# A change to a kernel

A Trainium2 kernel in raw Bass. Each change is traced through the code before it is run; then its result is given, and at the end why.

## The inputs

From the reference program:

~~~python
D_MODEL = 1024
BATCH = 1
SEQ = 512
DEPTH = 1
CHUNK = 64
D_MIX = D_MODEL
ATTN_HEADS = 8
ATTN_KV_HEADS = 2
HEAD_DIM = 64
ATTN_GROUP = ATTN_HEADS // ATTN_KV_HEADS
WINDOW = 128
WIN_CHUNKS = WINDOW // CHUNK
BAND = (WIN_CHUNKS + 1) * CHUNK
D_ATTN = ATTN_HEADS * HEAD_DIM
D_KV = ATTN_KV_HEADS * HEAD_DIM
POOL_WINDOWS = (2, 4, 8, 16)
POOL_GROUPS = len(POOL_WINDOWS)
D_POOL = D_MIX - D_ATTN
POOL_GROUP_DIM = D_POOL // POOL_GROUPS
D_IN = D_ATTN + 2 * D_KV + D_POOL
REL_BUCKETS = 32
REL_MAX_DIST = 128
PEER_KEYS = 128
PEER_EXPERTS = PEER_KEYS * PEER_KEYS
PEER_HEADS = 8
PEER_TOPK = 16
PEER_QDIM = 256
PEER_HALF = PEER_QDIM // 2
PEER_TOKEN_BLOCK = 128
EPS = 1e-6
NEG_INF = -1e30
DEPTH_2 = 2
GRID_W = 64
CTX_LEN = 256
N_MIXERS = 4
NORM_EPS = 1e-6
ROPE_THETA = 10000.0
BLOCK = 128
NEG_INF_2 = -1e30
DIFF_HEADS = D_MODEL // (2 * HEAD_DIM)
DIFF_V_DIM = 2 * HEAD_DIM
DIFF_QK_WIDTH = 2 * DIFF_HEADS * HEAD_DIM
DIFF_V_WIDTH = DIFF_HEADS * DIFF_V_DIM
def setup_inputs(seed=0):
    out = dict(first_inputs(seed))
    for name, value in second_inputs(seed + 1).items():
        if name != "x":
            out[name + "_2"] = value
    return out
def setup_inputs(seed=0):
    import zlib
    import numpy as np
    out = dict(_drawn_inputs(seed))
    spreads = {}
    factors = {'norm1_g': 4.196,
     'q_norm_g': 8.0,
     'k_norm_g': 8.0,
     'attn_sinks': 8.0,
     'pool_scale': 4.859,
     'norm2_g': 49.881,
     'norm2_2': 10.149,
     'diff_q_norm_2': 8.0,
     'diff_k_norm_2': 8.0,
     'diff_lam_q1_2': 64.0,
     'diff_lam_k1_2': 64.0,
     'diff_lam_q2_2': 200.0,
     'diff_lam_k2_2': 8.0,
     'diff_subln_2': 40.296,
     'rel_bias': 3.129,
     'sc_w_in_2': 3.597,
     'sc_conv_w_2': 3.606,
     'sc_w_out_2': 3.606}
    for name, (base, spread) in spreads.items():
        noise = np.random.default_rng([zlib.crc32(name.encode()), seed]).standard_normal(out[name].shape)
        drawn = base * np.exp(spread * noise) if base else spread * noise
        out[name] = jnp.asarray(drawn.astype(out[name].dtype))
    for name, factor in factors.items():
        out[name] = (out[name] * factor).astype(out[name].dtype)
    return out
~~~

## The kernel

This version passes the check below. Parts that the changes do not touch are left out, as marked.

~~~python
from contextlib import ExitStack
import numpy as np
import concourse.bass as bass
from concourse import mybir
F32 = mybir.dt.float32
F32R = mybir.dt.float32r
I32 = mybir.dt.int32
U32 = mybir.dt.uint32
ACT = mybir.ActivationFunctionType
ALU = mybir.AluOpType
AX_X = mybir.AxisListType.X
P = 128
D = 1024
DC = D // P
# ... lines 15 to 20 left out
EPS = 1e-6
LOW = -1e30
LOWEST = -3.4e38
HEADS = 8
BAND = 256
REL = 384
POOL_WINDOWS = (2, 4, 8, 16)
PEER_HEADS = 8
TOPK = 16
SLOTS = PEER_HEADS * TOPK
FF_TILES = 2816 // P
LAM_INIT = 0.2
BIG = 3.3e38
DOWN = 2.0 ** -14
U_WIN = 0
U_WOUT = U_WIN + 10
U_WQ = U_WOUT + DC
U_PEER = U_WQ + 2 * PEER_HEADS
GROUP = P // 2
GROUPS = P // GROUP
U_VALUES = U_PEER + P
U_DIFF = U_PEER + 2 * P
U_WO = U_DIFF + 3 * DC
FF_UNITS = 3 * FF_TILES
U_FF0 = U_WO + DC
U_SC = U_FF0 + FF_UNITS
U_SCO = U_SC + 3 * DC
U_FF1 = U_SCO + DC
N_UNITS = U_FF1 + FF_UNITS
RING = 8
AHEAD = 5
G = 128
DENSE = T - G
SECTIONS = 12
ADA_SLOTS = 6
ADA_LOW = 59
ADA_LOAD = 54
LOW_FROM = 20
ORDER = (1, 2, 3, 0)
EXP_AT = (5, 20, 35, 52)
SCATTERS = [(1, 0), (1, 1), (1, 2), (2, 0), (1, 3), (2, 1), (1, 4), (2, 2), (1, 5), (3, 0), (2, 3), (3, 1), (1, 6),
            (2, 4), (3, 2), (1, 7), (2, 5), (3, 3), (2, 6), (3, 4), (2, 7), (3, 5), (3, 6), (3, 7)]
SELECT_LOWS = {1: (0, 0, 0, 0), 2: (1, 2, 2, 1), 3: (4, 2, 2, 0), 0: (4, 2, 1, 0)}
JOIN_LOWS = {1: (0, 0, 0, 0, 0, 0, 0), 2: (1, 1, 1, 2, 1, 2, 1), 3: (2, 1, 1, 1, 2, 2, 0)}
ZEROS = 8
ACTS_AT = P - 3
LOADS_AT = P - 2
BURST = 4
# ... lines 69 to 76 stand in the diff
CTX_LOAD = 109
CTX_SQUARE = 112
FINAL = (6, 7, 0, 1, 2, 3, 4, 5)
def columns(widths):
    at, out = 0, {}
    for name, width in widths:
        out[name] = (at, width)
        at += width
    return out, (at + 15) // 16 * 16
PAR, N_PAR = columns([("norm1", 8), ("norm2", 8), ("qg", 1), ("kg", 1), ("pool_scale", 4), ("sinks", 8),
                      ("n1", 16), ("n2", 16), ("dq", 1), ("dk", 1), ("subln", 1), ("ada_b", 96),
                      ("c", 8), ("cc", 8), ("conv", 24), ("lam", 256), ("rel_bias", 8)])
CON, N_CON = columns([("ident", 128), ("blocks", 128), ("ones", 128), ("rot", 128), ("iota", 128),
                      ("one", 1), ("eps", 1), ("epsd", 1), ("inv", 64), ("pair", 4),
                      ("fold", G), ("token", 1)])
CON2, N_CON2 = columns([("onehot", REL), ("band", BAND)])
CONTEXT_STEPS = (0, 1, 4, 6)
HEAD_STEPS = [[("own", n)] + [("ctx", c) for c, at in enumerate(CONTEXT_STEPS) if at == n] for n in range(2 * DC)]
HEAD_ITEMS = [item for step in HEAD_STEPS for item in step]
N_ITEMS = len(HEAD_ITEMS)
def upto(kind, n):
    return HEAD_ITEMS.index((kind, n)) + 1
def build_program(nc, w_units, x_in, ctx_in, params, consts, consts2, trig, pool_w, subkeys, ada_w, out,
                  rel_dram, gate_dram, act_dram, x_dram):
    KB = 1024
    with ExitStack() as ctx:
        size = (nc.sbuf_bytes_remaining - 128) // 64 * 64
        base = (nc.sbuf_base + 63) // 64 * 64
        ctx.enter_context(nc.sbuf_tensor("arena", [P, size // 4], F32, align_bytes=64))
        def at(name, off, shape, dt=F32):
            assert off + int(np.prod(shape[1:])) * 4 <= size, (name, off, size)
            return nc.alloc_sbuf_tensor_at(name, shape, dt, offset=base + int(off))
        sems = {}
        def sem(name):
            if name not in sems:
                sems[name] = ctx.enter_context(nc.semaphore(name))
            return sems[name]
        hi = at("unit_hi", 0, [P, RING, D], F32R)
        lo = at("unit_lo", 32 * KB, [P, RING, D], F32R)
        raw = at("unit_raw", 32 * KB, [P, RING, D])
        stage = at("stage", 64 * KB, [P, 2, BUNCH, T])
        X = 80 * KB
        x = at("x", X, [P, DC, T])
        R0 = X + 16 * KB
        hn_hi = at("hn_hi", R0, [P, DC, T], F32R)
        hn_lo = at("hn_lo", R0 + 16 * KB, [P, DC, T], F32R)
        R1 = R0 + 32 * KB
        mix_hi = at("mix_hi", R1, [P, DC, T], F32R)
# ... lines 125 to 136 left out
        E = [at(f"swa_e{t}", off, [P, HEADS, BAND])
             for t, off in enumerate((72 * KB, R0, R0 + 24 * KB, R0 + 16 * KB))]
        PTs = at("swa_pt", R0 + 8 * KB, [P, 2 * HEADS, P])
        bias = at("swa_bias", 64 * KB, [P, HEADS, BAND])
        swm = [at(f"swa_small{t}", R2 + 28 * KB + 64 + 256 * t, [P, 8, HEADS]) for t in range(TT)]
        ptmp = at("pool_tmp", R1 + 16 * KB, [P, 3, T])
        qT = at("swa_q", R2, [P, 4, T])
        kT = at("swa_k", R2 + 8 * KB, [P, T])
        rcol = at("token_rstd", R2 + 28 * KB, [P, 8])
        vS = at("swa_v", R2 + 10 * KB, [P, TT, P])
        pT = at("pool_p", R2 + 12 * KB, [P, 4, T])
        poolw = at("poolw", R2 + 20 * KB, [P, 4, P])
        con2 = at("con2", R2 + 22 * KB, [P, N_CON2])
        relv = at("relv", R2 + 25 * KB, [HEADS, REL])
        zero = at("zero", R2 + 26 * KB + 512, [P, DENSE])
        assert R2 + 29 * KB + 64 <= NT
        subk = at("subk", R2, [P, 2 * PEER_HEADS, P])
        qh = at("qh", R2 + 8 * KB, [P, 2, T])
        left = at("left", R2 + 12 * KB, [P, TT, P])
        vals = at("vals", R1, [P, TT, 2 * PEER_HEADS, TOPK])
        idx = at("idx", R1 + 4 * KB, [P, TT, 2 * PEER_HEADS, TOPK], U32)
        cand = at("cand", R1 + 8 * KB, [P, PEER_HEADS, TOPK * TOPK])
        cand2 = at("cand2", R1 + 16 * KB, [P, PEER_HEADS, TOPK * TOPK])
        idxF = at("idxF", R1 + 4 * KB, [P, TT, 2 * PEER_HEADS, TOPK])
        best = at("best", R1 + 24 * KB, [P, PEER_HEADS, TOPK])
        pos = at("pos", R1 + 24 * KB + 512, [P, SLOTS], U32)
        posi = at("posi", R1 + 25 * KB, [P, SLOTS], U32)
        posj = at("posj", R1 + 25 * KB + 512, [P, SLOTS], U32)
        iF = at("iF", R1 + 26 * KB, [P, SLOTS])
        jF = at("jF", R1 + 26 * KB + 512, [P, SLOTS])
        dec = at("dec", R2 + 12 * KB, [P, SLOTS, TOPK])
        sel = at("sel", R2 + 4 * KB, [P, TT, 3, SLOTS])
        gsum = at("gate_sums", R2 + 20 * KB, [P, TT - 1, SLOTS])
        gidx = at("gate_at", R2 + 21 * KB + 512, [P, TT - 1, SLOTS], I32)
        gsm = at("gsm", R2 + 23 * KB, [P, 4, PEER_HEADS])
        expert = at("expert", R2 + 23 * KB + 512, [P, SLOTS])
        same = at("same", R2 + 12 * KB, [P, TOPK, SLOTS])
        turned = at("turned", R2 + 24 * KB, [P, DC, 32])
        pick_c = at("pick_c", R2 + 26 * KB, [P, 2, 32])
        csilu = at("csilu", R2 + 27 * KB, [P, 2, DC])
        araw = [at(f"araw{k}", off, [P, D]) for k, off in enumerate(
            (NT, NT + 4 * KB, NT + 8 * KB, R2, R1 + 16 * KB, R1 + 20 * KB))]
        acc = at("ada_sums", R1, [P, 2, 2, D])
        assert R2 + 28 * KB <= NT
        mine = at("mine", R1 + 28 * KB, [P, G])
        row_at = at("row_at", R1 + 28 * KB + 2560, [P, G], I32)
        act_at = at("act_at", R1 + 28 * KB + 3072, [P, G], I32)
        picked = at("picked", R1 + 28 * KB + 3584, [P, G])
# ... lines 185 to 192 stand in the diff
        gel = at("gel", R2 + 16 * KB, [P, 2, T])
        pf = at("pf", R2 + 20 * KB, [P, 2, T])
        pp_hi = at("pp_hi", R1, [P, 2, 4, T], F32R)
        pp_lo = at("pp_lo", R1 + 16 * KB, [P, 2, 4, T], F32R)
        cfirst = at("context_first", R1, [P, DC, TC])
        csq = at("context_squares", R1 + 8 * KB, [P, DC, TC])
        crstd = at("context_rstd", R2 + 28 * KB, [P, TC])
        cnrm = at("context_nrm", R0 + 24 * KB, [P, DC, TC])
        cT = at("cT", 64 * KB, [P, DC, TC])
        cn_hi = at("cn_hi", 72 * KB, [P, DC, TC], F32R)
        cn_lo = at("cn_lo", 64 * KB, [P, DC, TC], F32R)
        Kd = at("Kd", R2, [P, DC, KEYS])
        Vd = [at(f"Vd{h}", (R1 + 16 * KB if h < 5 else R2 + 9 * KB) + 3 * KB * h, [P, KTS, P]) for h in range(HEADS)]
        Qd = at("Qd", R1, [P, DC, T])
        cs = at("cs", X, [P, 2, T])
        nb = at("nb", X + 4 * KB, [P, 4, T])
        rtmp = at("rtmp", X + 12 * KB, [P, T])
        rotg = at("rot_gains", X + 14 * KB, [P, 2, P])
        Ed = [at(f"Ed{k}", off, [P, 2, KEYS]) for k, off in enumerate((X, R0, R0 + 6 * KB))]
        PTd = [at(f"PTd{h}", off, [P, KTS, T]) for h, off in enumerate((R0 + 12 * KB, 68 * KB))]
        ob = at("ob", 64 * KB, [P, T])
        small = R1 + 31 * KB
        stats = at("stats", small, [P, 2, 2, 4])
        lamt = at("lamt", small + 128, [P, 72])
        onorm = at("out_norm", small + 512, [P, 3, HEADS, TT])
        Od = [at(f"Od{h}", (R0 + 24 * KB if h < 4 else R2 + 25 * KB) + 2 * KB * h, [P, T]) for h in range(HEADS)]
        cb = at("cb", R2, [P, 2, T])
        cu = at("cu", R2 + 4 * KB, [P, 2, T + 8])
        yc = at("yc", R2 + 9 * KB, [P, 2, T])
        ps = ctx.enter_context(nc.psum_tensor("ps", [P, 8, 512], F32))
        def pc(name, a=0, n=None):
            o, w = PAR[name]
            return par[:, o + a:o + a + (w - a if n is None else n)]
        def cc(name, a=0, n=None):
            o, w = CON[name]
            return con[:, o + a:o + a + (w - a if n is None else n)]
        ident, blocks, ones, rot, iota = (cc(n) for n in ("ident", "blocks", "ones", "rot", "iota"))
        eps, epsd = cc("eps"), cc("epsd")
        def mod(layer, section):
            s = 6 * layer + section
            return modraw[:, s, 0:8]
        def gain(k):
            return gmod[:, 8 * k:8 * k + 8]
        NORMS = [(x, T, pc("norm1"), None, hn_hi, hn_lo),
                 (x, T, pc("norm2"), None, hn_hi, hn_lo),
                 (x, T, gain(0), mod(0, 0), hn_hi, hn_lo),
                 None,
                 (x, T, gain(2), mod(0, 3), hn_hi, hn_lo),
                 (x, T, gain(3), mod(1, 0), hn_hi, hn_lo),
                 (x, T, gain(4), mod(1, 3), hn_hi, hn_lo)]
        SQUARES_BANK = (7, 7, 7, 7, 7, 0, 7)
        WHOLE = {0: 0, 3: 1, 2: 2, 5: 3}
        SEAM = {1: 0, 4: 1, 6: 2}
        HALVES = (slice(0, T // 2), slice(T // 2, T))
        def turn_bank(m):
            return ps[:, (6 if m < DC else 2) + m % 2, :]
        def band_bank(t):
            four = ps[:, 0:4, :] if t else ps[:, 4:8, :]
            return four.rearrange("p b n -> p (b n)").rearrange("p (h k) -> p h k", h=HEADS)
        def seam_bank(k, j):
            return 6 if k == 6 and j == 0 else j % 2
        def seam_sq(c):
            return ps[:, 2 + c % 2, 0:T // 2]
        def seam_nrm(c):
            return ps[:, 4 + c % 2, 0:T // 2]
        def seam_rstd(h):
            return ps[:, 6, HALVES[h]]
        landed = [sem(f"unit_landed{i}") for i in range(RING)]
        hi_ready, lo_ready, unit_used = sem("hi_ready"), sem("lo_ready"), sem("unit_used")
        value_lo_ready = sem("value_lo_ready")
        mine_at = sem("mine_at")
# ... lines 264 to 270 stand in the diff
        x_loaded, con2_in = [sem(f"x_loaded{c}") for c in range(DC)], sem("con2_in")
        x_done = sem("x_done")
        out_stored = sem("out_stored")
        sq_ready = sem("sq_ready")
        sq_added = sem("sq_added")
        mean_ready = sem("mean_ready")
        rel_mm = sem("rel_mm")
        win_v = sem("win_v")
        win_ev = sem("win_ev")
        win_sq = sem("win_sq")
        win_bs = sem("win_bs")
        hn_ready = sem("hn_ready")
        half_full, half_added = sem("half_full"), sem("half_added")
        half_sq, half_summed = sem("half_sq"), sem("half_summed")
        half_mean, half_std = sem("half_mean"), sem("half_std")
        half_nrm, half_hi, half_ready = sem("half_nrm"), sem("half_hi"), sem("half_ready")
        hn_hi_ready = sem("hn_hi_ready")
        qn_done = sem("qn_done")
        pool_d = sem("pool_d")
        pool_mm = sem("pool_mm")
        pool_done = sem("pool_done")
        swa_lo = sem("swa_lo")
        swa_s = sem("swa_s")
        swa_read = sem("swa_read")
        swa_p = sem("swa_p")
        swa_pt = sem("swa_pt")
        swa_t = sem("swa_t")
        swa_o = sem("swa_o")
        q_ev = sem("q_ev")
        tk_done = sem("tk_done")
        sc_ready = sem("sc_ready")
        subk_in = sem("subk_in")
        gel_done = sem("gel_done")
        p_ready = sem("p_ready")
        y_full = sem("y_full")
        ada_used = sem("ada_used")
        ada_summed = sem("ada_summed")
        ada_turned = sem("ada_turned")
        hd_sq = sem("hd_sq")
        hd_done = sem("hd_done")
        hd_bs = sem("hd_bs")
        hd_turned = sem("hd_turned")
        hd_ev = sem("hd_ev")
        hd_rot = sem("hd_rot")
        v_done, v_ev = sem("v_done"), sem("v_ev")
        at_exp = sem("at_exp")
        at_s = sem("at_s")
        at_p = sem("at_p")
# ... lines 319 to 376 left out
        def _(sp):
            def load_unit(u, per=0, i=None, of=None):
                s = u % RING
                if i is None:
                    if u >= RING:
                        sp.wait_ge(unit_used, u - RING + 1)
                    src = w_units[u if of is None else of]
                else:
                    sp.wait_ge(unit_used, i * per + (u - RING + 1))
                    src = w_units[bass.ds(i * per + u, 1)].rearrange("a p n -> (a p) n")
# ... lines 387 to 414 left out
                             zero[:, :].unsqueeze(1).broadcast_to([P, n, DENSE])).then_inc(zeroed, 16)
            load_range(U_WIN + 17, U_PEER + RING)
            def load_ada(m):
                if m >= ADA_SLOTS:
                    sp.wait_ge(ada_used, m - ADA_SLOTS + 1)
                sp.dma_start(araw[m % ADA_SLOTS][:, :], ada_w[m]).then_inc(ada_landed[m % ADA_SLOTS], 16)
            sp.wait_ge(half_ready, 2 * DC)
            sp.wait_ge(sc_ready, 2 * PEER_HEADS)
            for u in range(P):
                load_unit(U_PEER + RING + u)
                if u == CTX_LOAD:
                    sp.wait_ge(mod_ready, SECTIONS)
                    sp.dma_start(cfirst[:, :, :], ctx_in).then_inc(ctx_in_sem, 16)
                if u == ADA_LOAD:
                    sp.wait_ge(mine_at, 2)
                for m in range(2 * (u - ADA_LOAD), 2 * (u - ADA_LOAD) + 2):
                    if 0 <= m < SECTIONS * DC:
                        load_ada(m)
            sp.wait_ge(a_stored[0], 16 * (P // BUNCH // 2))
            sp.dma_start(cT[:, :, :], ctx_in).then_inc(ctx_in_sem, 16)
            load_range(U_PEER + RING + P, U_DIFF + DC)
            for n in range(2 * DC):
                load_unit(U_DIFF + DC + n, of=U_DIFF + DC + (n + DC) % (2 * DC))
            load_range(U_DIFF + 3 * DC, N_UNITS)
            for c in range(DC):
                sp.wait_ge(x_done, X_ALL - DC + c + 1)
                sp.dma_start(out[:, c], x[:, c]).then_inc(out_stored, 16)
            sp.wait_ge(out_stored, 16 * DC)
        @block.gpsimd
        def _(pool):
            def low_part(u, per=0, i=None):
                pool.wait_ge(hi_ready, u + 1 if i is None else i * per + (u + 1))
                for part in range(4):
                    cols = slice(part * (D // 4), (part + 1) * (D // 4))
                    last = nc.gpsimd.tensor_tensor(lo[:, u % RING, cols], raw[:, u % RING, cols],
                                                   hi[:, u % RING, cols].bitcast(F32), ALU.subtract)
                last.then_inc(lo_ready, 1)
            def low_range(a, b):
                while a < b and a % RING:
                    low_part(a)
                    a += 1
                n = max(0, (b - a) // RING)
                if n:
                    with pool.Fori(0, n) as i:
                        for k in range(RING):
                            low_part(a + k, RING, i)
                for u in range(a + n * RING, b):
                    low_part(u)
# ... lines 463 to 473 stand in the diff
                pool.indirect_dma_start(gate_dram.rearrange("i j (t o) -> (i j t) o", o=1),
                                        bass.IndirectOffsetOnAxis(gidx[:, t - 1, k:k + 1], 0),
                                        gsum[:, t - 1, k:k + 1], None).then_inc(scattered[t - 1], 16)
            nc.gpsimd.memset(zero[:, :], 0.0).then_inc(zero_made, 1)
            low_range(0, U_PEER + LOW_FROM)
            pool.wait_ge(zeroed, 16 * ZEROS)
            for n, (t, h) in enumerate(SCATTERS):
                pool.wait_ge(heads_joined, PEER_HEADS * (t - 1) + h + 1)
                if h:
                    pool.wait_ge(scattered[t - 1], 16 * TOPK * h)
                for k in range(TOPK):
                    burst, of = (TOPK * n + k) // BURST, TOPK * len(SCATTERS) // BURST
                    if k % BURST == 0:
                        pool.wait_ge(hi_ready, U_PEER + LOW_FROM + STEPS * burst // of + 2)
# ... lines 488 to 504 stand in the diff
        def _(pe):
            mm = nc.tensor.matmul
            def unit_chunk(u, c):
                s, cols = u % RING, slice(c * P, (c + 1) * P)
                return hi[:, s, cols], lo[:, s, cols]
            def mm3(dst, wh, wl, ah, al, start, stop):
                mm(dst, wh, ah, start=start, stop=False)
                mm(dst, wh, al, start=False, stop=False)
                return mm(dst, wl, ah, start=False, stop=stop)
            def unit_in(u, per=0, i=None):
                made, n = lo_ready, u + 1
                if U_PEER + LOW_FROM <= u < U_DIFF + LAG:
                    made, n = value_lo_ready, u + 1 - (U_PEER + LOW_FROM)
                elif u >= U_DIFF + LAG:
                    n -= U_DIFF + LAG - (U_PEER + LOW_FROM)
                pe.wait_ge(made, n if i is None else i * per + n)
            def project(u, dst, ah, al, per=0, i=None, ready=None):
                unit_in(u, per, i)
                for c in range(DC):
                    if ready is not None:
                        pe.wait_ge(ready[0], ready[1] + c + 1)
                    wh, wl = unit_chunk(u, c)
                    last = mm3(dst, wh, wl, ah[:, c], al[:, c], c == 0, c == DC - 1)
                last.then_inc(unit_used, 1)
            def norm(k):
                W = NORMS[k][1]
                pe.wait_ge(sq_added, (DC - 1) * (WHOLE[k] + 1))
                mm(ps[:, SQUARES_BANK[k], :W], ones, std[:, :W], start=True, stop=True).then_inc(mean_ready, 1)
            def seam_mean(k, h):
                pe.wait_ge(half_summed, (DC - 1) * (2 * SEAM[k] + h + 1))
                mm(ps[:, SQUARES_BANK[k], HALVES[h]], ones, std[:, HALVES[h]], start=True, stop=True)\
                    .then_inc(half_mean, 1)
            def seam_projection(k, u0, x0, ready=None):
                for h in range(2):
                    for n in range(DC):
                        j = DC * h + n
                        if j >= DC + 2:
                            pe.wait_ge(x_done, x0 + n - 1)
                        elif j >= 2:
                            pe.wait_ge(half_added, DC * SEAM[k] + j - 1)
                        unit_in(u0 + n)
                        for c in range(DC):
                            if ready is not None and j == 0:
                                pe.wait_ge(ready, c + 1)
                            wh, wl = unit_chunk(u0 + n, c)
                            last = mm3(ps[:, seam_bank(k, j), 0:T // 2], wh, wl, mix_hi[:, c, HALVES[h]],
                                       mix_lo[:, c, HALVES[h]], c == 0, c == DC - 1)
# ... lines 552 to 600 left out
            for n in range(10):
# ... lines 602 to 604 left out
                if n < 9:
                    project(u, ps[:, n % 4, :], hn_hi, hn_lo, ready=(hn_ready, 0) if n == 0 else None)
# ... lines 607 to 675 left out
            def key_unit(u, i=None):
# ... lines 677 to 679 left out
                if i is None and u == CTX_SQUARE + DC + 2:
                    pe.wait_ge(sq_added, (DC - 1) * (WHOLE[3] + 1))
# ... lines 682 to 700 left out
            def value_unit(v, i=None, first=False, final=False):
# ... lines 702 to 704 left out
                for n, m in enumerate(FINAL if final else range(DC)):
# ... lines 706 to 708 left out
                    last = mm3(ps[:, (4 + m) % DC, G:T], wh, wl, gp_hi[:, v % 4, 0:DENSE], gp_lo[:, v % 4, 0:DENSE], first,
                               final)
                    if final:
                        if n == 0:
                            pe.wait_ge(row_added, G)
                        last = mm(ps[:, (4 + m) % DC, 0:G], own[:, m * P:(m + 1) * P], cc("fold"), start=True,
# ... lines 715 to 733 left out
            def rotate(m):
                pe.wait_ge(hd_ev, upto("own", m))
# ... lines 736 to 753 left out
            pe.wait_ge(hn_ready, DC * (WHOLE[3] + 1))
# ... lines 755 to 759 left out
            for c in range(DC):
                pe.wait_ge(hn_ready, DC * WHOLE[2] + c + 1)
# ... lines 762 to 766 left out
            for n in range(DC):
                if n >= 2:
                    pe.wait_ge(hd_ev, upto("own", n - 2))
# ... lines 770 to 775 left out
            for n in range(DC):
                pe.wait_ge(hd_ev, upto("own", DC + n - 2))
# ... lines 778 to 907 left out
            for j in range(DC):
                if j >= 2:
                    pe.wait_ge(sc_y, j - 1)
                for a in range(3):
                    project(U_SC + 3 * j + a, ps[:, 2 * a + j % 2, :], hn_hi, hn_lo,
                            ready=(hn_ready, DC * WHOLE[5]) if j + a == 0 else None)
# ... lines 914 to 916 left out
        def _(act):
# ... lines 918 to 928 left out
            def square(k, c):
# ... lines 930 to 934 left out
                if c >= 3:
                    act.wait_ge(sq_added, (DC - 1) * WHOLE[k] + c - 2)
                activation(std[:, :W] if c == 0 else sq[:, c % 2, :W], src[:, FINAL[c] if k == 2 else c], ACT.Square)\
                    .then_inc(sq_ready, 1)
            def norm(k, squares=False, ahead=()):
# ... lines 940 to 944 left out
                act.wait_ge(mean_ready, WHOLE[k] + 1)
                if ahead:
                    split_hi(ahead[0])
                activation(std[:, :W], ps[:, SQUARES_BANK[k], :W], ACT.Sqrt, bias=eps, scale=P / D).then_inc(std_ready, 1)
                for c in range(DC):
                    act.wait_ge(nrm_ready, DC * (WHOLE[k] - 1) + c + 1)
# ... lines 951 to 955 left out
                    if c % 2 == 0 and c // 2 + 1 < len(ahead):
                        split_hi(ahead[c // 2 + 1])
# ... lines 958 to 966 left out
            def seam_root(k, h):
                act.wait_ge(half_mean, 2 * SEAM[k] + h + 1)
                activation(seam_rstd(h), ps[:, SQUARES_BANK[k], HALVES[h]], ACT.Sqrt, bias=eps, scale=P / D)\
# ... lines 970 to 1023 left out
            activation(std[:, :], ps[:, 7, :], ACT.Sqrt, bias=eps, scale=P / D)
            activation(rcol[:, 0:TT], ps[:, 5, 0:TT], ACT.Sqrt, bias=eps, scale=P / D).then_inc(std_ready, 1)
# ... lines 1026 to 1108 left out
            def load_acts(g, i=None):
                units = slice(BUNCH * g, BUNCH * (g + 1)) if i is None else bass.ds(i * (4 * BUNCH) + BUNCH * g, BUNCH)
                act.dma_start(abuf[:, g % 2], act_dram[units, :, G:T].rearrange("u j t -> j u t"))\
                    .then_inc(a_loaded[g % 2], 16)
            for u in range(P):
# ... lines 1114 to 1121 left out
                if u == CTX_SQUARE + DC + 3:
                    act.wait_ge(mean_ready, WHOLE[3] + 1)
                    activation(crstd[:, :], ps[:, 4, 0:TC], ACT.Sqrt, bias=eps, scale=P / D).then_inc(std_ready, 1)
                if u == ACTS_AT:
# ... lines 1126 to 1128 left out
                    act.wait_ge(mean_ready, WHOLE[3] + 1)
# ... lines 1130 to 1151 left out
            def context_high(c):
                act.wait_ge(nrm_ready, DC * (WHOLE[3] - 1) + c + 1)
# ... lines 1154 to 1169 left out
            act.wait_ge(hn_ready, DC * (WHOLE[2] + 1))
# ... lines 1171 to 1173 left out
            def evict(kind, n):
# ... lines 1175 to 1177 left out
                if kind == "own":
# ... lines 1179 to 1185 left out
                for to, of in moves:
                    last = activation(nb[to, i % 4, :], ps[of, n % 2 if kind == "own" else 2 + n % 2, :], ACT.Square)
                last.then_inc(hd_sq, 1)
                for to, of in moves:
                    last = activation(dst[to], src[of], ACT.Copy)
# ... lines 1191 to 1314 left out
        def _(dve):
# ... lines 1316 to 1321 left out
            def square_sum(k, c):
                W = NORMS[k][1]
                dve.wait_ge(sq_ready, DC * WHOLE[k] + c + 1)
                if c > 1:
                    dve.wait_ge(sq_added, (DC - 1) * WHOLE[k] + c - 1)
                V.tensor_tensor(std[:, :W], std[:, :W], sq[:, c % 2, :W], ALU.add).then_inc(sq_added, 1)
            def norm(k, sums=False):
# ... lines 1329 to 1331 left out
                dve.wait_ge(std_ready, WHOLE[k] + 1)
                link(V.reciprocal(rstd[:, :W], std[:, :W]))
                def low(c):
                    dve.wait_ge(hn_hi_ready, DC * WHOLE[k] + c + 1)
                    if shift is None:
                        V.tensor_tensor(dst_lo[:, c], nrm[:, c % 2, :W], dst[:, c].bitcast(F32),
                                        ALU.subtract).then_inc(hn_ready, 1)
                    else:
                        V.scalar_tensor_tensor(dst_lo[:, c], nrm[:, c % 2, :W], shift[:, c:c + 1],
                                               dst[:, c].bitcast(F32), ALU.add, ALU.subtract).then_inc(hn_ready, 1)
                for c in range(DC):
                    if DC * WHOLE[k] + c >= 2:
                        dve.wait_ge(hn_ready, DC * WHOLE[k] + c - 1)
# ... lines 1345 to 1349 left out
            def seam(k, u0, gate=None):
                gains, shift = NORMS[k][2:4]
                def add(h, n):
# ... lines 1353 to 1357 left out
                    if gate is None:
                        last = V.tensor_tensor(xs, bank, xs, ALU.add)
                    else:
                        last = V.scalar_tensor_tensor(xs, bank, gate[:, n:n + 1], xs, ALU.mult, ALU.add)
                    last.then_inc(x_done if h else half_added, 1)
                def sum_up(h, c):
# ... lines 1364 to 1367 left out
                    V.tensor_tensor(std[:, HALVES[h]], seam_sq(c), std[:, HALVES[h]], ALU.add)\
# ... lines 1369 to 1378 left out
                def low(h, c):
# ... lines 1380 to 1383 left out
                    else:
                        last = V.scalar_tensor_tensor(hn_lo[:, c, HALVES[h]], of, shift[:, c:c + 1], high,
                                                      ALU.add, ALU.subtract)
                    last.then_inc(half_ready, 1)
                for n in range(DC):
                    add(0, n)
# ... lines 1390 to 1392 left out
                for n in range(DC):
                    add(1, n)
# ... lines 1395 to 1413 left out
            for c in range(DC):
                dve.wait_ge(hn_hi_ready, c + 1)
                V.scalar_tensor_tensor(hn_lo[:, c], x[:, c], pc("norm1", c, 1), hn_hi[:, c].bitcast(F32), ALU.mult,
                                       ALU.subtract).then_inc(hn_ready, 1)
# ... lines 1418 to 1434 left out
            def pool_sums(g):
# ... lines 1436 to 1440 left out
                while k < w:
                    V.tensor_copy(ptmp[:, b, 0:k], src[:, 0:k])
                    link(V.tensor_tensor(ptmp[:, b, k:T], src[:, k:T], src[:, 0:T - k], ALU.add))
# ... lines 1444 to 1449 left out
            for n in range(9):
# ... lines 1451 to 1453 left out
                if n == 8:
                    dve.wait_ge(bias_in, 16)
                    dve.wait_ge(con2_in, 32)
                    link(V.tensor_tensor(bias[:, :, :], bias[:, :, :],
                                         con2[:, o2:o2 + w2].unsqueeze(1).broadcast_to([P, HEADS, BAND]), ALU.add))
                if n >= 6:
                    pool_sums(n - 6)
            def band_max(t):
# ... lines 1462 to 1464 left out
                V.scalar_tensor_tensor(e[:, :, k0:BAND], S[:, :, k0:BAND], HD ** -0.5, bias[:, :, k0:BAND],
                                       ALU.mult, ALU.add).then_inc(swa_read, 1)
# ... lines 1467 to 1471 left out
            def band_share(t):
                e, sm = E[t], swm[t]
                dve.wait_ge(swa_e, t + 1)
                link(V.tensor_tensor(sm[:, 6, :], sm[:, 4, :], sm[:, 5, :], ALU.add))
# ... lines 1476 to 1533 left out
            def ada_part(m):
# ... lines 1535 to 1542 left out
                for v in range(2 if s < 2 else 1):
                    part, c = acc[:, s % 2, v], csilu[:, v, k:k + 1]
                    if k == 0:
                        last = V.tensor_scalar(part, araw[m % ADA_SLOTS][:, :], c, None, ALU.mult)
                    else:
                        last = V.scalar_tensor_tensor(part, araw[m % ADA_SLOTS][:, :], c, part, ALU.mult, ALU.add)
                last.then_inc(ada_used, 1)
            def turn(s):
# ... lines 1551 to 1555 left out
                V.tensor_tensor(modraw[:, s].rearrange("p (v n) -> p v n", v=2),
                                turned[:, :, 0:2].rearrange("p n v -> p v n"),
                                pc("ada_b", DC * s, DC).unsqueeze(1).broadcast_to([P, 2, DC]), ALU.add)\
# ... lines 1559 to 1564 left out
            def select(t):
# ... lines 1566 to 1569 left out
                link(V.tensor_tensor(cand[:, :, :].rearrange("p h (i j) -> p h i j", i=TOPK),
                                     pair[0].unsqueeze(3).broadcast_to(full), pair[1].unsqueeze(2).broadcast_to(full),
                                     ALU.add))
# ... lines 1573 to 1600 left out
                link(V.scalar_tensor_tensor(expert[:, :], sel[:, t, 0, :], float(P), sel[:, t, 1, :], ALU.mult, ALU.add))
# ... lines 1602 to 1604 left out
                to = gate if t else mine[:, :].rearrange("p (h k) -> p h k", k=TOPK)
                link(V.tensor_tensor(to, gate, gsm[:, 1, :].unsqueeze(2).broadcast_to([P, PEER_HEADS, TOPK]), ALU.mult))
            def join_gates(t):
                V.tensor_copy(gsum[:, t - 1, 0:TOPK], sel[:, t, 2, 0:TOPK])
                link(V.tensor_scalar(sel[:, t, 0, :], expert[:, :], float(DENSE), cc("token"), ALU.mult, ALU.add))
                link(V.tensor_scalar(gidx[:, t - 1, :], sel[:, t, 0, :], float((t - 1) * P), None, ALU.add))
# ... lines 1611 to 1621 left out
            def gains():
                dve.wait_ge(mod_ready, SECTIONS)
                for k, (name, layer, section, v) in enumerate([("n1", 0, 1, 0), ("n1", 0, 1, 1), ("n2", 0, 4, 0),
                                                               ("n1", 1, 1, 0), ("n2", 1, 4, 0)]):
                    V.scalar_tensor_tensor(gain(k), modraw[:, 6 * layer + section, DC * v:DC * (v + 1)], 1.0,
                                           pc(name, DC * layer, DC), ALU.add, ALU.mult)
                link(V.tensor_copy(gain(6), modraw[:, 0, DC:2 * DC]))
                V.sem_inc(gains_ready, 1)
            def context_beside(u):
                c = u - CTX_SQUARE - LAG - 1
                if 1 <= c < DC:
                    dve.wait_ge(sq_ready, DC * WHOLE[3] + c + 1)
                    if c > 1:
                        dve.wait_ge(sq_added, (DC - 1) * WHOLE[3] + c - 1)
                    V.tensor_tensor(csq[:, 0, :], csq[:, 0, :], csq[:, c, :], ALU.add).then_inc(sq_added, 1)
                if c == DC + 4:
                    dve.wait_ge(std_ready, WHOLE[3] + 1)
                    link(V.reciprocal(crstd[:, :], crstd[:, :]))
            for t in ORDER[:-1]:
                select(t)
                join_gates(t)
            select(ORDER[-1])
            V.tensor_scalar(row_at[:, :], expert[:, :], float(U_VALUES * P), None, ALU.add).then_inc(mine_at, 1)
            V.tensor_scalar(act_at[:, :], expert[:, :], float(T), cc("token"), ALU.mult, ALU.add).then_inc(mine_at, 1)
            lows(ADA_LOW - key_lows[0])
            for u in range(ADA_LOW, P + LAG):
                lows(1)
                for m in range(2 * (u - ADA_LOW), 2 * (u - ADA_LOW) + 2):
                    if m < SECTIONS * DC:
                        ada_part(m)
                s, after = (u - ADA_LOW - 8) // 4, (u - ADA_LOW - 8) % 4
                if after == 0 and 0 <= s < SECTIONS:
                    turn(s)
                if u == CTX_LOAD + 3:
                    gains()
                context_beside(u)
            def weigh(v):
                g, k = v // BUNCH, v % BUNCH
                s, n = v // SPAN, v % SPAN
                if v == 0:
                    dve.wait_ge(g_first, 16)
                elif n == 0 or v == BUNCH:
                    dve.wait_ge(g_loaded[s % 2], 16 * (s // 2 + 1))
                if k == 0:
                    dve.wait_ge(a_loaded[g % 2], 16 * (g // 2 + 1))
                if v >= 4:
                    dve.wait_ge(unit_used, U_VALUES + v - 3)
                    dve.wait_ge(p_ready, v - 3)
                V.tensor_tensor(gp[:, v % 4, 0:DENSE], abuf[:, g % 2, k], gbuf[:, s % 2, n], ALU.mult)\
                    .then_inc(w_chain, 1)
            def value_lo(v):
                dve.wait_ge(p_hi_ready, v + 1)
                V.tensor_tensor(gp_lo[:, v % 4, 0:DENSE], gp[:, v % 4, 0:DENSE], gp_hi[:, v % 4, 0:DENSE].bitcast(F32),
# ... lines 1675 to 1692 stand in the diff
            def context_scale(c):
                dve.wait_ge(ctx_in_sem, 32)
                dve.wait_ge(unit_used, U_VALUES)
                V.scalar_tensor_tensor(cnrm[:, c], cT[:, c], gain(1)[:, c:c + 1], crstd[:, :], ALU.mult, ALU.mult)\
                    .then_inc(nrm_ready, 1)
            def context_low(c):
                dve.wait_ge(hn_hi_ready, DC * WHOLE[3] + c + 1)
                V.scalar_tensor_tensor(cn_lo[:, c], cnrm[:, c], gain(6)[:, c:c + 1], cn_hi[:, c].bitcast(F32), ALU.add,
                                       ALU.subtract).then_inc(hn_ready, 1)
            weigh(0)
            for v in range(P):
                if v + 1 < P:
                    weigh(v + 1)
                value_lo(v)
                unit_low(U_VALUES + v + LAG)
                if 2 <= v < 6:
                    for c in range(2 * (v - 2), 2 * (v - 2) + 2):
                        context_scale(c)
                if 6 <= v < 10:
                    for c in range(2 * (v - 6), 2 * (v - 6) + 2):
                        context_low(c)
                for k in range(G):
                    if ROW_STEPS[k] == v:
                        add_row(k)
            for n, m in enumerate(FINAL):
                dve.wait_ge(y_full, n + 1)
                V.tensor_tensor(x[:, m], ps[:, (4 + m) % DC, :], x[:, m], ALU.add).then_inc(x_done, 1)
                if n > 1:
                    square_sum(2, n - 1)
            square_sum(2, DC - 1)
            norm(2)
            dve.wait_ge(x_spilled, 16)
            for v in range(2):
                link(V.tensor_tensor(lamt[:, 0:HD], pc("lam", 2 * v * HD, HD), pc("lam", (2 * v + 1) * HD, HD), ALU.mult))
                link(V.reduce_sum(lamt[:, HD + v:HD + v + 1], lamt[:, 0:HD], AX_X))
            link(V.tensor_scalar(gain(8)[:, 0:1], pc("dq"), HD ** -0.5, None, ALU.mult))
            V.tensor_scalar(rotg[:, 0, :], rot, pc("dk"), None, ALU.mult)
            V.tensor_scalar(rotg[:, 1, :], rot, gain(8)[:, 0:1], None, ALU.mult)
            V.tensor_scalar(gain(7), pc("subln").broadcast_to([P, DC]), (1.0 - LAM_INIT) * DOWN ** 0.5, None, ALU.mult)\
                .then_inc(lam_s, 1)
            dve.wait_ge(lam_s, 1)
            def head_inverse(i):
                dve.wait_ge(hd_std, i + 1)
                link(V.reciprocal(nb[:, i % 4, :], nb[:, i % 4, :]))
            def own_head(m):
                i = upto("own", m) - 1
                dst, g = (Kd[:, m, 0:T], pc("dk")) if m < DC else (Qd[:, m - DC, :], gain(8)[:, 0:1])
                dve.wait_ge(hd_rot, m + 1)
# ... lines 1741 to 1744 left out
                link(V.tensor_tensor(dst, dst, rtmp[:, :], ALU.add))
# ... lines 1746 to 1759 left out
            for kind, n in HEAD_ITEMS:
                if kind == "own":
# ... lines 1762 to 1768 left out
            link(V.tensor_scalar(lamt[:, 69:70], lamt[:, 68:69], -LAM_INIT, None, ALU.add))
# ... lines 1770 to 1775 left out
            def at_combine(a):
                dve.wait_ge(at_exp, 3 * a + 3)
                V.scalar_tensor_tensor(Ed[a % 3][:, 0, :], Ed[a % 3][:, 0, :], stats[:, a % 2, 0, 3:4],
                                       Ed[a % 3][:, 1, :], ALU.mult, ALU.add).then_inc(at_p, 1)
# ... lines 1780 to 1840 left out
            def feed_forward(L, U, x0):
# ... lines 1842 to 1853 left out
                def add_down(g, u, i=None, sums=False):
                    for m in range(DC):
# ... lines 1856 to 1860 left out
                        V.scalar_tensor_tensor(x[:, m], ps[:, 4 + m % 4, :], mod(L, 5)[:, m:m + 1], x[:, m],
                                               ALU.mult, ALU.add).then_inc(x_done, 1)
# ... lines 1863 to 1882 left out
            for j in range(DC):
# ... lines 1884 to 1889 left out
                for w in range(1, 3):
                    link(V.scalar_tensor_tensor(yc[:, b], cu[:, b, w:w + T], pc("conv", DC * w + j, 1), yc[:, b],
                                                ALU.mult, ALU.add))
# ... lines 1893 to 1905 left out
def constants():
# ... lines 1907 to 1927 left out
    put("fold", r[:, None] % G == np.arange(G)[None, :])
    put("token", (r % G)[:, None])
# ... lines 1930 to 1955 left out
def kernel(**inputs):
# ... lines 1957 to 1959 left out
    def tiles(w):
        return w.reshape(DC, P, -1, P).transpose(2, 1, 0, 3).reshape(-1, P, D)
# ... lines 1962 to 1965 left out
    q_w = w_in[:, 0:512].reshape(D, HEADS, HD)[:, order].reshape(D, 512)
    o_w = np.concatenate([w_out[:512].reshape(HEADS, HD, D)[order].reshape(512, D), w_out[512:]])
    u_w = g["peer_u"][0].reshape(P, P, DC, P).transpose(0, 3, 2, 1).reshape(P, P, D)
    v_w = g["peer_v"][0].reshape(P, P, D)
# ... lines 1970 to 1976 left out
    def ff(L):
        gu = tiles(g["ffn_w_gate_up_2"][L])
        gate, up = gu[:FF_TILES], gu[FF_TILES:]
        down = g["ffn_w_down_2"][L].reshape(FF_TILES, P, D)
        pairs = np.stack([gate, up], axis=1).reshape(-1, P, D)
# ... lines 1982 to 1985 left out
    sc = tiles(g["sc_w_in_2"][0]).reshape(3, DC, P, D)
    parts += ff(0)
    parts.append(np.stack([sc[1], sc[2], sc[0]], axis=1).reshape(-1, P, D))
    parts.append(tiles(g["sc_w_out_2"][0]))
    parts += ff(1)
    w_units = np.concatenate(parts)
# ... lines 1992 to 2012 left out
    arrays = {
        "w_units": w_units,
# ... lines 2015 to 2022 left out
        "ada_units": g["ada_w_2"].reshape(2, DC, P, 6, D).transpose(0, 3, 1, 2, 4).reshape(SECTIONS * DC, P, D),
# ... lines 2024 to 2029 left out
    return np.ascontiguousarray(y.transpose(2, 1, 0)).reshape(1, T, D)
~~~

## The check

Each version is built for the chip and then run in the instruction-level simulator with its race detector on. The run must end, and the outputs must be finite and agree with the reference within bounds. A version can fail by a data race, a semaphore race, a deadlock, NaN or inf, wrong values, a read of memory that it has not written, or a refusal by the build. The simulator fills memory that was never written with NaN and refuses most reads of bytes that still belong to an earlier tile. The race detector takes semaphore waits and drains, with what follows from them, as order. Queue order serves between TensorE's matmuls and transposes, except in the row-tile case below; on another engine it does not order a compute instruction's write after an earlier compute instruction's read, whatever the distance. It also counts as data races, when nothing orders them, two engines on one PSUM bank and 32-partition quadrant, reads included; two matmuls from different row tiles of one tiling mode into one bank and quadrant; and two Pool instructions in which different Q7 cores both read or both write the same 16 partitions, the cores being counted from each operand's start partition. A wait on an engine's compute instruction covers its earlier compute instructions. Most reads of SBUF or PSUM bytes last written under another tensor's name are refused, padding included.

## Change 1, to the kernel above

~~~diff
--- before.py
+++ after.py
@@ -69,8 +69,10 @@
 STEPS = 96
 BUNCH = 4
 SPAN = 8
-ROWS = 4
+ROWS = 7
+EARLY_ROWS = 5
 PICKS = 16
+BATCHES = 4
 LAG = AHEAD - 1
 FIRST_ROW = 8
 LAST_ROW = 125
@@ -185,8 +187,8 @@
         gbuf = at("gbuf", R1, [P, 2, SPAN, DENSE])
         abuf = at("abuf", NT, [P, 2, BUNCH, DENSE])
         assert 8 * SPAN * DENSE <= 24 * KB and 8 * BUNCH * DENSE <= 12 * KB
-        vrows = at("value_rows", R0, [P, ROWS, D])
-        own = at("own_values", R0 + 4 * ROWS * KB, [P, D])
+        vrows = [at(f"value_rows{k}", R0 + (4 * k if k < 4 else 4 * k + 4) * KB, [P, D]) for k in range(ROWS)]
+        own = at("own_values", R0 + 16 * KB, [P, D])
         gp_hi = at("gp_hi", R2, [P, 4, T], F32R)
         gp_lo = at("gp_lo", R2 + 8 * KB, [P, 4, T], F32R)
         gp = at("gp", R2 + 16 * KB, [P, 4, T])
@@ -264,7 +266,7 @@
         zero_made, zeroed = sem("zero_made"), sem("zeroed")
         heads_joined = sem("heads_joined")
         scattered = [sem(f"scattered{t}") for t in range(TT - 1)]
-        picks_in = [sem(f"picks_in{k}") for k in range(G // PICKS)]
+        picks_in = [sem(f"picks_in{k}") for k in range(BATCHES)]
         rows_in = [sem(f"rows_in{k}") for k in range(ROWS)]
         row_added = sem("row_added")
         consts_in = sem("consts_in")
@@ -463,11 +465,11 @@
             def pick(k):
                 pool.indirect_dma_start(picked[:, k:k + 1], None, act_dram.rearrange("u j (t o) -> (u j t) o", o=1),
                                         bass.IndirectOffsetOnAxis(act_at[:, k:k + 1], 0))\
-                    .then_inc(picks_in[k // PICKS], 16)
+                    .then_inc(picks_in[k // PICKS % BATCHES], 16)
             def fetch(k):
                 if k >= ROWS:
                     pool.wait_ge(row_added, k - ROWS + 1)
-                pool.indirect_dma_start(vrows[:, k % ROWS, :], None, w_units.rearrange("u p n -> (u p) n"),
+                pool.indirect_dma_start(vrows[k % ROWS][:, :], None, w_units.rearrange("u p n -> (u p) n"),
                                         bass.IndirectOffsetOnAxis(row_at[:, k:k + 1], 0))\
                     .then_inc(rows_in[k % ROWS], 16)
             def scatter(t, k):
@@ -488,17 +490,19 @@
                     scatter(t, TOPK * h + k)
             pool.wait_ge(mine_at, 2)
             pool.wait_ge(unit_used, U_VALUES)
+            for k in range(EARLY_ROWS):
+                fetch(k)
             for s in a_stored:
                 pool.wait_ge(s, 16 * (P // BUNCH // 2))
             for k in range(PICKS):
                 pick(k)
-            for k in range(ROWS):
-                fetch(k)
-            for k in range(ROWS, G):
-                ahead = PICKS + 2 * (k - ROWS) if k < ROWS + PICKS else 2 * PICKS - ROWS + k
-                for n in range(ahead, ahead + (2 if k < ROWS + PICKS else 1)):
-                    if n < G:
-                        pick(n)
+            for k in range(EARLY_ROWS, G):
+                at_once = 2 if k < EARLY_ROWS + PICKS else 1
+                ahead = PICKS + 2 * (k - EARLY_ROWS) if at_once == 2 else 2 * PICKS - EARLY_ROWS + k
+                for n in range(ahead, min(ahead + at_once, G)):
+                    pick(n)
+                if k == EARLY_ROWS:
+                    pool.wait_ge(hn_ready, DC * (WHOLE[3] + 1))
                 fetch(k)
             low_range(U_DIFF + LAG, N_UNITS)
         @block.tensor
@@ -1675,18 +1679,20 @@
                                 ALU.subtract).then_inc(p_ready, 1)
             def weigh_picks(b):
                 cols = slice(PICKS * b, PICKS * (b + 1))
-                dve.wait_ge(picks_in[b], 16 * PICKS)
+                dve.wait_ge(picks_in[b % BATCHES], 16 * PICKS * (b // BATCHES + 1))
                 link(V.tensor_tensor(picked[:, cols], picked[:, cols], mine[:, cols], ALU.mult))
             def add_row(k):
                 if k % PICKS == 0:
                     weigh_picks(k // PICKS)
                 dve.wait_ge(rows_in[k % ROWS], 16 * (k // ROWS + 1))
+                row = vrows[k % ROWS][:, :].rearrange("p (b n) -> p b n", b=DC)
+                part = ps[:, :, 0:G]
                 if k == 0:
-                    last = V.tensor_scalar(own[:, :], vrows[:, 0, :], picked[:, 0:1], None, ALU.mult)
+                    last = V.tensor_scalar(part, row, picked[:, 0:1], None, ALU.mult)
                 else:
                     dve.wait_ge(row_added, k)
-                    last = V.scalar_tensor_tensor(own[:, :], vrows[:, k % ROWS, :], picked[:, k:k + 1], own[:, :],
-                                                  ALU.mult, ALU.add)
+                    to = own[:, :].rearrange("p (b n) -> p b n", b=DC) if k == G - 1 else part
+                    last = V.scalar_tensor_tensor(to, row, picked[:, k:k + 1], part, ALU.mult, ALU.add)
                 last.then_inc(row_added, 1)
             ROW_STEPS = [FIRST_ROW + (k if k < PICKS else PICKS + (k - PICKS) * (LAST_ROW - FIRST_ROW - PICKS) // (G - PICKS))
                          for k in range(G)]
~~~

### Trace

1. The diff, hunk by hunk.
- Constants: `ROWS` 4 → 7, new `EARLY_ROWS = 5`, `BATCHES = 4`.
- SBUF: `vrows` becomes seven tensors `value_rows0..6` in the R0 region; `own` stays at R0 + 16 KB.
- Semaphores: `picks_in` has 4 entries instead of 8; `rows_in` has 7.
- `pick`, `fetch`: `picks_in[k // PICKS % BATCHES]`, destination `vrows[k % ROWS]`.
- Pool order: five fetches move ahead of the `a_stored` waits; the pick schedule is re-indexed; a wait on `hn_ready` comes before `fetch(5)`.
- `weigh_picks`: the wait becomes `16 * PICKS * (b // BATCHES + 1)`.
- `add_row`: the running sum moves from `own` to `part = ps[:, :, 0:G]`, columns 0:128 of all eight PSUM banks; only k = 127 writes `own`.

2. SBUF placement. Each row tensor is [128, 1024] fp32, 4 KB. Offsets from R0: k = 0..3 at 0, 4, 8, 12 KB; `own` at 16 to 20 KB; k = 4, 5, 6 at 20, 24, 28 KB. The last ends at 32 KB, which is R1, so `gbuf` at R1 is untouched. Slots 5 and 6 cover R0 + 24 KB to 32 KB, the bytes of `cnrm` ([P, DC, TC] at R0 + 24 KB; 8 KB if TC is `CTX_LEN` = 256).

3. Is `cnrm` finished before `fetch(5)` overwrites it? `context_scale` writes it at v = 2..5 and `context_low` reads it at v = 6..9, each incrementing `hn_ready`. `WHOLE[3]` = 1, so the new wait is `hn_ready` ≥ 16: eight increments from the first norm and eight from `context_low`. Each `context_low(c)` first waits `hn_hi_ready` ≥ 8 + c + 1, which stands for the ScalarE side of chunk c; the body of `context_high` is left out. Can this wait close a cycle? `context_low` ends at v = 9. `add_row(0)` at v = 8 and `add_row(1)` at v = 9 need `fetch(0)`, `fetch(1)` and picks 0..15, all issued before the Pool wait. The VectorE therefore reaches 16 without `fetch(5)`.

4. The early fetches. `fetch(0..4)` write R0 to R0 + 16 KB and R0 + 20 to 24 KB, bytes of `hn_hi` and `hn_lo`. They follow `pool.wait_ge(unit_used, U_VALUES)`, so every unit before the value units has been consumed by TensorE, and `mine_at` ≥ 2, which covers `row_at`. The printed TensorE readers of `hn_hi` and `hn_lo` up to that point are thereby ordered ahead.

5. Ring of rows. `fetch(7)` waits `row_added` ≥ 1, `fetch(127)` waits ≥ 121 and reuses slot 1 after row 120. `add_row(7)` waits `rows_in[0]` ≥ 32, `add_row(127)` waits `rows_in[1]` ≥ 16 · 19. Each slot holds one DMA in flight at a time.

6. Pick schedule. k = 5 issues picks 16, 17; k = 20 issues 46, 47; k = 21 has `ahead` = 32 − 5 + 21 = 48; k = 100 issues 127; from k = 101 the range is empty. Every pick is issued once. Sharing of `picks_in`: pick 64, the first of batch 4, goes to `picks_in[0]` at k = 37, after `fetch(36)` waited `row_added` ≥ 30, which follows `weigh_picks(0)` in `add_row(0)`. Pick 112 (batch 7, `picks_in[3]`) is at k = 85, after `row_added` ≥ 78, past `weigh_picks(3)` at row 48. Batches 5 and 6 start at k = 53 and 69, after `row_added` ≥ 46 and ≥ 62, past rows 16 and 32. The first wait for 256 can be met only by the first batch, and 512 only with both complete. `weigh_picks(4)` at row 64 needs pick 79, issued at k = 52, behind `row_added` ≥ 45, already met.

7. Operand legality in `add_row`. `part` is fp32 [128, 8, 128] in PSUM, written by VectorE with a 4-byte dtype. `scalar_tensor_tensor(to, row, picked[:, k:k + 1], part, ...)` has one PSUM tensor input, within the limit of one that the Trainium skill's page "PSUM — Partial Sum Buffer" states. `part` is first written at k = 0 under the name `ps`, and read at k ≥ 1 after `row_added` ≥ k. `own` is written whole at k = 127 before TensorE passes `row_added` ≥ G.

8. Who else touches those banks meanwhile? `value_unit` runs `mm3(ps[:, (4 + m) % DC, G:T], ...)` for m over all eight, so each unit v writes columns 128:512 of every bank on all partitions. The columns are disjoint from 0:128, but the bank and quadrants are the same. The same page says two engines on one bank and quadrant collide even at disjoint columns, and the check counts that pair as a data race.

9. Does a wait separate them? `ROW_STEPS[0]` = 8. In trip v = 8 VectorE runs `weigh(9)`, which waits `unit_used` ≥ U_VALUES + 6: value units 0..5 are complete. `value_lo(8)` then increments `p_ready`. Apart from the wait on VectorE's own work in `link`, `add_row(0)` waits only on `picks_in[0]` and `rows_in[0]`, both DMA semaphores whose Pool chain knows `unit_used` ≥ U_VALUES only. So units 6, 7 and 8 are not ordered before the write of `part`. In the other direction, they consume `gp_hi`, `gp_lo` made by `value_lo(6..8)`, all earlier than `add_row(0)`, and the printed wait on `row_added` in `value_unit` is under `if final`. Lines 702 to 704 and 706 to 708 are left out; they are unchanged code from a version in which `add_row` touched no PSUM. For unit 6 to be ordered after `add_row(0)`, TensorE would need a signal issued after it; the first such `p_ready` comes from `value_lo(9)`, and `weigh(10)` ahead of it waits for unit 6 to complete, so the passing code cannot contain such a wait. `unit_low` is also left out; it handles the ring slot of unit v + 4, whose previous user is unit v − 4. The pair `tensor_scalar(part, ...)` and the matmuls of unit 6 onward is unordered.

10. Later trips. A middle row, k = 64, has step 8 + 16 + 48 · 101 // 112 = 67, where `weigh(68)` knows units up to 64 only; the same overlap recurs. k = 127 at step 8 + 16 + 100 = 124 reads `part` beside units 122 to 124. Arithmetically the sum itself would be sound: the matmuls address only G:T until the final fold, which follows `row_added` ≥ G.

11. Weighing. Placement, `cnrm` reuse, the row ring and the shared `picks_in` close on printed waits. The semaphore count goes from 12 to 11 for these two lists. The fault that remains is structural, present on every schedule, and first met at v = 8: VectorE writes all eight PSUM banks while TensorE accumulates into the same banks and quadrants with no order between them. A build refusal of the eight-bank operand is a lesser possibility that the printed lines do not support. The forecast is a data race by PSUM bank conflict at `add_row(0)`.

Verdict before the run: it fails with a data race (chance of passing: 4 in 100).

### Result

The version failed with a data race.

~~~text
PsumBankConflict: PSUM bank conflict (core 0): DVE WRITE(ps) and the earlier PE WRITE(ps) both use PSUM bank 0, partitions 0-31, and nothing orders them: the earlier instruction is PE instruction #4721 and engine DVE is only synchronized with PE instructions through #4682.
Prior Instruction I-7386 :  PE Matmult out=[dt.float32@ps_set+128:[[4096, 128], [1, 384]]] in=[dt.float32r@gp_hi_131_set+1536:[[2048, 128], [1, 384]], dt.float32r@unit_lo_50_set+1536:[[8192, 128], [1, 128]]] start_tensor_calc=False stop_tensor_calc=False tile_size=(128, 128) tile_position=(0, 0) 
Current Instruction I-18650 : DVE TensorScalarPtr wait:S[rows_in0]>=16 out=[dt.float32@ps_set:[[4096, 128], [512, 8], [1, 128]]] in=[dt.float32@value_rows0_123_set:[[1024, 128], [1, 1024]], dt.float32@picked_120_set:[[128, 128], [1, 1]]] op0=AluOpType.mult reverse0=False op1=AluOpType.bypass reverse1=False apply_transpose=False is_tensor_scalar_addr=False is_scalar_tensor_tensor=False is_tensor_tensor_scan=False negate_second_output=False  update:S[row_added]++1
~~~

## Trying a fix

Step 9 found it. I-18650 is `add_row(0)`, writing `part`; I-7386 is value unit 7's third product for m = 4, in bank 0. Instruction #4721 lies beyond #4682, VectorE's last known PE instruction. The running sum must leave the banks that `value_unit` uses; SBUF tensor `own` is still reserved.

~~~diff
--- before.py
+++ after.py
@@ -1686,12 +1686,10 @@
                     weigh_picks(k // PICKS)
                 dve.wait_ge(rows_in[k % ROWS], 16 * (k // ROWS + 1))
-                row = vrows[k % ROWS][:, :].rearrange("p (b n) -> p b n", b=DC)
-                part = ps[:, :, 0:G]
+                row = vrows[k % ROWS][:, :]
                 if k == 0:
-                    last = V.tensor_scalar(part, row, picked[:, 0:1], None, ALU.mult)
+                    last = V.tensor_scalar(own[:, :], row, picked[:, 0:1], None, ALU.mult)
                 else:
                     dve.wait_ge(row_added, k)
-                    to = own[:, :].rearrange("p (b n) -> p b n", b=DC) if k == G - 1 else part
-                    last = V.scalar_tensor_tensor(to, row, picked[:, k:k + 1], part, ALU.mult, ALU.add)
+                    last = V.scalar_tensor_tensor(own[:, :], row, picked[:, k:k + 1], own[:, :], ALU.mult, ALU.add)
                 last.then_inc(row_added, 1)
             ROW_STEPS = [FIRST_ROW + (k if k < PICKS else PICKS + (k - PICKS) * (LAST_ROW - FIRST_ROW - PICKS) // (G - PICKS))
~~~

No row addition touches PSUM any more; `row_added` ≥ k orders each update of `own`, and ≥ G orders TensorE's read. The space is the 4 KB between row slots 3 and 4. The seven slots, early fetches and shared `picks_in` stay. The risk is a second fault behind the first: an unprinted reader of R0 during the early fetches, or of `cnrm` at slots 5 and 6. The printed waits cover both, so a pass is likely. Chance of passing: 88 in 100.

The patched version passed the check.

The run confirms that with the sum in `own` the check passes; the patched version was not run on a chip. The patch cures the fault. It gives up the PSUM running sum and keeps the seven slots, early fetches and shared `picks_in`, none of which was tested alone. No other printed place needs mending. The forecast's "The printed waits cover both" is too strong: for a reader that is not printed the printed lines cannot show it, and `context_high` is left out.

## Why change 1 failed

The deciding rule comes from the check and from the Trainium skill's page "PSUM — Partial Sum Buffer": two engines on one bank and quadrant collide even at disjoint columns. Before the change `add_row` summed in SBUF, and the fold's wait for `row_added` ≥ G was enough.

By that page a chip would be harmed too if the two overlap: status 1004, with the colliding VectorE write mostly dropped (not run).

The trace in hindsight. Steps 8 and 9 decided it. The gap of 4721 − 4682 = 39 instructions fits step 9's bound of units 0..5: 24 matmuls for unit 6 and 15 for m = 0..4 of unit 7. Step 9 reached the right end with three slips. `value_lo` writes `gp_lo` and only reads `gp_hi`. Its "cannot contain such a wait" was shown for `p_ready` alone: a TensorE wait on `row_added` ≥ 1 ahead of unit 6 would close no cycle by the printed waits. Its closing "unit 6 onward" should be units 6 to 8, since unit 9 needs `value_lo(9)`, which comes after `add_row(0)`.

Step 9 rested on left-out lines of `value_unit` and `unit_low`; the message confirms that no wait there orders the pair. Step 3 rested on the left-out `context_high` and, with step 2, on TC = 256. Step 11's claim that the `cnrm` reuse closes on printed waits therefore goes further than the printed lines. Step 10's remark that the sum "would be sound" was not run.

The build accepted the eight-bank operand, which settles step 11's doubt. The patched version keeps the placement, early fetches, row ring and shared `picks_in`, so steps 2 to 6 hold in the simulator. The trace named no second fault, and the run showed none.

To carry over. When a change moves a VectorE accumulator into unused columns of PSUM, list the TensorE and ScalarE instructions that access the same bank and quadrant during that span and find the waits that order them against each VectorE access; disjoint columns do not separate them.
